# A change to a kernel

A Trainium2 kernel in raw Bass. Each change is traced through the code before it is run; then its result is given, and at the end why.

## The inputs

From the reference program:

~~~python
D_MODEL = 1024
BATCH = 1
SEQ = 1024
DEPTH = 2
DEC_BATCH = 8
DEC_SEQ = 4
PAST_LEN = 256
PAGE_SIZE = 128
N_A_LAYERS = DEPTH // 2
N_B_LAYERS = DEPTH - N_A_LAYERS
D_RNN = D_MODEL
N_LRU_BLOCKS = 8
LRU_BLOCK = D_RNN // N_LRU_BLOCKS
LRU_C = 8.0
CONV_A_WIDTH = 4
N_HEADS = 16
HEAD_DIM = D_MODEL // N_HEADS
D_FF = 3 * D_MODEL
CONV_F_WIDTH = 3
Q_BLOCK = 128
FORGET_BIAS_OFFSET = 3.0
RMS_EPS = 1e-6
kernel_name = "yoco_hawk_fox_convffn_step"
~~~

The reference program's inputs, by name, type and shape:

~~~text
x_prompt: float32 [1, 1024, 1024]
x_sample: float32 [8, 4, 1024]
cache_k: float32 [20, 128, 16, 64]
cache_v: float32 [20, 128, 16, 64]
cache_logf: float32 [20, 128, 16]
state_lru_h: float32 [1, 8, 1024]
state_lru_conv: float32 [1, 8, 3, 1024]
state_ffn_conv: float32 [2, 8, 2, 3072]
page_table: int32 [8, 2]
norm_a_g: float32 [1, 1024]
w_a_in: float32 [1, 1024, 2048]
conv_a_w: float32 [1, 4, 1024]
conv_a_b: float32 [1, 1024]
w_a_gate: float32 [1, 8, 128, 256]
b_a_gate: float32 [1, 8, 256]
lru_lambda: float32 [1, 1024]
w_a_out: float32 [1, 1024, 1024]
norm_f_g: float32 [2, 1024]
w_f_in: float32 [2, 1024, 6144]
conv_f_w: float32 [2, 3, 3072]
conv_f_b: float32 [2, 3072]
w_f_out: float32 [2, 3072, 1024]
norm_kv_g: float32 [1024]
w_kv: float32 [1024, 2064]
b_forget: float32 [16]
norm_b_g: float32 [1, 1024]
w_q: float32 [1, 1024, 1024]
w_o: float32 [1, 1024, 1024]
norm_out_g: float32 [1024]
~~~

## The kernel

This version passes the check below. Parts that the changes do not touch are left out, as marked.

~~~python
from contextlib import ExitStack
import numpy as np
import concourse.bass as bass
from concourse import mybir
F32 = mybir.dt.float32
F32R = mybir.dt.float32r
BF16 = mybir.dt.bfloat16
I32 = mybir.dt.int32
ALU = mybir.AluOpType
ACT = mybir.ActivationFunctionType
P = 128
D = 1024
KT = D // P
SEQ = 1024
DB, DS = 8, 4
NS = DB * DS
T = SEQ + NS
CH = T // 3
TAIL = SEQ - 2 * CH
NH, HD = 16, 64
NHP = NH // 2
PAST, PAGE = 256, 128
NPG = PAST // PAGE
# ... lines 24 to 27 left out
NQB = SEQ // P
# ... lines 29 to 34 left out
B_CONSTS = 6 + DB * NPG
# ... lines 36 to 43 left out
J_O = J_QKV + 3 * NHP
# ... lines 45 to 51 left out
PVS = 1 + NQB
def hybrid_step_kernel(nc, ins, outs):
    ctx = ExitStack()
    with ctx:
        base = (nc.sbuf_base + 31) // 32 * 32
        end = [base]
        def at(name, shape, dt, offset):
            return nc.alloc_sbuf_tensor_at(name, shape, dt, offset=offset)
# ... lines 60 to 64 left out
        def sem(name):
            return ctx.enter_context(nc.semaphore(name))
        o_x7 = end[0] + 4 * (KT - 1) * T
        X = at("X", [P, KT, T], F32, region(KT * T))
        o_x = region(2 * KT * T)
        end_x = o_x + 8 * KT * T
        XH = at("XH", [P, KT, T], F32R, o_x)
        XL = at("XL", [P, KT, T], F32R, o_x + 4 * KT * T)
# ... lines 73 to 79 left out
        RS = at("RS", [P, T], F32, region(T))
# ... lines 81 to 84 left out
        ident = at("ident", [P, P], F32, region(P))
        cvec = at("cvec", [P, 2], F32, region(8))
        ptab = at("ptab", [1, DB * NPG], I32, region(16))
# ... lines 88 to 93 left out
        RW = SEQ + WA - 1 + DB * (DS + WA - 1)
# ... lines 95 to 101 left out
        XCH = at("XCH", [P, T], F32R, o); o += 4 * T
# ... lines 103 to 107 left out
        SQ = [GR[:, 0, :], GR[:, 1, :], GI[:, 0, :], GI[:, 1, :], TM[:, 0, :], TM[:, 1, :], U[:, 0, :], U[:, 1, :]]
        aS = at("aS", [P, KT, DB, DS + 1], F32, o_c)
        bS = at("bS", [P, KT, DB, DS + 1], F32, o_c + 4 * 320)
        apar = at("apar", [P, KT, 8], F32, o_s)
        clam = at("clam", [P, KT, 2], F32, o_s + 4 * 64)
        cst = at("cst", [P, KT, DB, WA - 1], F32, o_s + 4 * 80)
        cop = at("cop", [P, KT, WA - 1], F32, o_s + 4 * 272)
        cos = at("cos", [P, KT, DB, WA - 1], F32, o_s + 4 * 296)
        hl = at("hl", [P, KT, 1 + DB], F32, o_c + 4 * 640)
        FYH = at("FYH", [P, FT, T], F32R, o_y)
        FYL = at("FYL", [P, FT, T], F32R, o_y + 4 * FT * T)
        GW = SEQ + WF - 1 + DB * (DS + WF - 1)
# ... lines 120 to 125 left out
        fst = at("fst", [P, FT, DB, WF - 1], F32, o_s + 4 * 24)
        fop = at("fop", [P, FT, WF - 1], F32, o_s + 4 * 120)
        fos = at("fos", [P, FT, DB, WF - 1], F32, o_s + 4 * 136)
# ... lines 129 to 131 left out
        QHL, KHH, KLL = [], [], []
        for h in range(2):
            QHL.append(at(f"QHL{h}", [P, SEQ], F32R, o)); o += 4 * SEQ
            KHH.append(at(f"KHH{h}", [P, SEQ], F32R, o)); o += 4 * SEQ
        KLL.append(at("KLL0", [P, SEQ], F32R, o)); o += 4 * SEQ
        KLL.append(at("KLL1", [P, SEQ], F32R, o_x7))
        KLL1_last = at("KLL1_last", [P, SEQ], F32R, o_y)
        NF_last = at("NF_last", [P, SEQ], F32, o_y + 4 * T)
        YO = at("YO", [P, KT, 2, T], F32R, o_y)
        YOH, YOL = YO[:, :, 0, :], YO[:, :, 1, :]
        VV = at("VV", [P, NQB, 4, HD], F32R, o); o += 8 * SEQ
        SB = at("SB", [P, 2, SEQ], F32, o); o += 8 * SEQ
        o_p = o
        PTH = [at("PTH", [P, NQB, 2, P], F32R, o_p), at("PTH_odd", [P, NQB // 2, 2, P], F32R, o_u)]
        PTL = [at("PTL", [P, NQB, 2, P], F32R, o_p + 8 * SEQ),
               at("PTL_odd", [P, NQB // 2, 2, P], F32R, o_u + 4 * SEQ)]
        VS = at("VS", [P, T], F32, o_p + 12 * SEQ)
        o += 12 * SEQ + 4 * T
        NF = at("NF", [P, SEQ], F32, o); o += 4 * SEQ
        DFc = at("DFc", [P, DK], F32, o); o += 4 * DK
        SEL = at("SEL", [P, 2 * NS], F32, o); o += 8 * NS
        QD = at("QD", [P, DB, 2, DS], F32, o); o += 8 * NS
        assert o <= end_y
        CC = at("CC", [P, DB, PAST], F32, o_u)
        QXd = at("QXd", [P, DB, DB * 2 * DS + 2 * DS], F32, o_c)
# ... lines 157 to 163 stand in the diff
        LP = at("LP", [P, NPG, DB, NH], F32, o_p + 12 * DK)
        LNX = at("LNX", [NS, DB, NH], F32, o_p + 12 * DK + 4 * 256)
        ON16 = at("ON16", [NH, SEQ], F32, o_p + 12 * DK + 4 * 384)
        maskF = at("maskF", [P, P], F32, o_p + 8 * SEQ + 4 * 512)
        o_t = o_c + 4 * 864
        nmax = at("nmax", [P, UNITS], F32, o_t)
        lsum = at("lsum", [P, UNITS], F32, o_t + 4 * 32)
        linv = at("linv", [P, UNITS], F32, o_t + 4 * 64)
        bfg = at("bfg", [NH, 1], F32, o_t + 4 * 96)
        identB = at("identB", [P, P], BF16, o_t + 4 * 128)
        maskB = at("maskB", [P, P], BF16, o_t + 4 * 192)
        psum = ctx.enter_context(nc.psum_tensor("psum", [P, 8, 512], F32))
        def acc(slot):
            return psum[:, 3 * slot:3 * slot + 3, 0:CH]
        S_ps = psum[:, 0:2, :].rearrange("p a b -> p (a b)")
        O_ps = psum[:, 2, :]
        T_alt = psum[:, 3:5, :].rearrange("p a b -> p (a b)")
        T_ps = psum[:, 6:8, :].rearrange("p a b -> p (a b)")
        HALF = [slice(0, HD), slice(HD, P)]
        def t_unit(c, v):
            return T_alt if c == NHP - 1 and v % 2 else T_ps
        def v_place(c):
            return T_alt if c == NHP - 1 else T_ps
        def pt_buf(bufs, c, d):
            return bufs[d % 2 if c == NHP - 1 else 0]
        def pt_unit(bufs, c, v):
            return pt_buf(bufs, c, (v - 1) // 2)[:, 0:UNIT_OF[v][1] + 1, v % 2, :]
        def t_blocks(c, v):
            i = UNIT_OF[v][1]
# ... lines 193 to 198 stand in the diff
        gain_ld, ones_ld, const_ld, gw_ld = sem("gain_ld"), sem("ones_ld"), sem("const_ld"), sem("gw_ld")
        x_ld = [sem(f"x_ld{n}") for n in range(KT)]
        raw_ld = [sem("raw_ld0"), sem("raw_ld1")]
        w_gained, w_hi, w_ready = sem("w_gained"), sem("w_hi"), sem("w_ready")
        job_done, acc_read = sem("job_done"), sem("acc_read")
        x_hi, x_lo, sq_done, sq_sum = sem("x_hi"), sem("x_lo"), sem("sq_done"), sem("sq_sum")
        ms_done, sqrt_done, rstd_ready = sem("ms_done"), sem("sqrt_done"), sem("rstd_ready")
        gw_hi, gw_lo, lam_step = sem("gw_hi"), sem("gw_lo"), sem("lam_step")
        a_pad, a_win, a_rows, a_conv = sem("a_pad"), sem("a_win"), sem("a_rows"), sem("a_conv")
        xc_done, xc_hi, xc_lo = sem("xc_done"), sem("xc_hi"), sem("xc_lo")
        gate_mm, gate_rd = sem("gate_mm"), sem("gate_rd")
        tanh_done, a0_done, m_done, mm2_done = sem("tanh_done"), sem("a0_done"), sem("m_done"), sem("mm2_done")
        a_done, root_done, ix_done, b_done = sem("a_done"), sem("root_done"), sem("ix_done"), sem("b_done")
        scan_done, hs_done, h_dec = sem("scan_done"), sem("hs_done"), sem("h_dec")
        sq_acc, root_ready, rc_ready, rs_t = sem("sq_acc"), sem("root_ready"), sem("rc_ready"), sem("rs_t")
        col_done = sem("col_done")
        rs_act, rs_dve, x_free = sem("rs_act"), sem("rs_dve"), sem("x_free")
        br_gelu, y_done, y_hi, y_lo = sem("br_gelu"), sem("y_done"), sem("y_hi"), sem("y_lo")
        a_out = sem("a_out")
        f_pad, f_par, f_win, f_rows = sem("f_pad"), sem("f_par"), sem("f_win"), sem("f_rows")
        f_c1, f_c2, f_c3, f_gelu = sem("f_c1"), sem("f_c2"), sem("f_c3"), sem("f_gelu")
        h_done, h_hi, h_lo, f_out = sem("h_done"), sem("h_hi"), sem("h_lo"), sem("f_out")
        b_const, fg_one, fg_step, fg_act = sem("b_const"), sem("fg_one"), sem("fg_step"), sem("fg_act")
        lf_ready, lf_out, nf_out = sem("lf_ready"), sem("lf_out"), sem("nf_out")
        lnt, lnx, df_mm, df_rd, qx_zero = sem("lnt"), sem("lnx"), sem("df_mm"), sem("df_rd"), sem("qx_zero")
        nf_ld, sel_ld, mask_ready = sem("nf_ld"), sem("sel_ld"), sem("mask_ready")
        logits_seen, probs_seen = sem("logits_seen"), sem("probs_seen")
        cc_ld = [sem(f"cc_ld{b}") for b in range(DB)]
        q_hi, q_lo, k_hi, k_lo, qd_done = sem("q_hi"), sem("q_lo"), sem("k_hi"), sem("k_lo"), sem("qd_done")
# ... lines 228 to 233 stand in the diff
        yo_done, y_out = sem("yo_done"), sem("y_out")
        y_mm, y_evicted, y_squared, y_summed = sem("y_mm"), sem("y_evicted"), sem("y_squared"), sem("y_summed")
        y_col, y_root, y_rcol, y_rs = sem("y_col"), sem("y_root"), sem("y_rcol"), sem("y_rs")
        def wait(eng, s, v):
            if not isinstance(v, int) or v > 0:
                eng.wait_ge(s, v)
        def wait_apart(eng, s, v, seen):
            eng.wait_ge(s, v)
            if not isinstance(v, int):
                eng.sem_inc(seen, 1)
        def fixed(first, per, step):
            return (first + per * step, 0, 0) if isinstance(step, int) else (first, per, step)
        def shape_of(J):
            for f in (J_F0, J_F1):
                if f <= J < f + FSTEPS * FJ:
                    return (KT * P if (J - f) % FJ < 2 * FT else FT * P), False
            if J == J_FG:
                return KT * NH, True
            return KT * P, J_QKV <= J < J_O
        def load_weights(sp, src, first, per=0, step=0):
            first, per, step = fixed(first, per, step)
            J, par, (n, _) = first + per * step, first % 2, shape_of(first)
            wait(sp, w_ready, J - 1)
            sp.dma_start(WR[:, par, 0:n], src).then_inc(raw_ld[par], 16)
        def hi_weights(act, first, per=0, step=0):
# ... lines 259 to 267 left out
            nc.scalar.activation(WH[:, par, 0:n], WR[:, par, 0:n], ACT.Copy).then_inc(w_hi, 1)
# ... lines 269 to 276 left out
        def k_step(k, slot, wslot, xh, xl, nk, m=P):
            wh = WH[:, wslot, k * m:(k + 1) * m]
            wl = WL[:, wslot, k * m:(k + 1) * m]
            for w, x, part in ((wh, xh, 0), (wh, xl, 1), (wl, xh, 2)):
                for c in range(3):
                    mm = nc.tensor.matmul(psum[0:m, 3 * slot + c, 0:CH], w, x[:, k, c * CH:(c + 1) * CH],
                                          start=(k == 0 and part == 0), stop=(k == nk - 1 and part == 2),
                                          skip_group_check=True)
            return mm
        def job(pe, first, per, step, xh, xl, nk=KT, before_k=None, after_k=None, m=P, freed=None):
# ... lines 287 to 289 left out
            for k in range(nk):
                if before_k:
                    before_k(k)
                mm = k_step(k, par, par, xh, xl, nk, m)
                if k == nk - 1:
                    mm.then_inc(job_done, 1)
                elif freed is not None:
                    mm.then_inc(freed, 1)
# ... lines 298 to 301 left out
        def split_hi(act, p, d, ready, value, gain=None, split=True):
            act.wait_ge(ready, value)
            if split and gain is None:
                nc.scalar.activation(XH[:, d, :], X[:, d, :], ACT.Copy).then_inc(x_hi, 1)
            elif split:
                nc.scalar.activation(XH[:, d, :], X[:, d, :], ACT.Identity,
# ... lines 308 to 310 left out
            nc.scalar.activation(square_to(d), X[:, d, :], ACT.Square).then_inc(sq_done, 1)
        def split_lo(dve, p, d, gain=None):
            dve.wait_ge(x_hi, KT * p + d + 1)
            if gain is None:
                ins_ = nc.vector.tensor_tensor(XL[:, d, :], X[:, d, :], XH[:, d, :].bitcast(F32), ALU.subtract)
            else:
                ins_ = nc.vector.scalar_tensor_tensor(XL[:, d, :], X[:, d, :], gains[:, gain, d:d + 1],
# ... lines 318 to 347 left out
        def windows(x, start, rows):
            return x[:, start:start + DB * rows].rearrange("p (b r) -> p b r", r=rows)
        def scaled_in(dve, slot, buf, pad, rows):
# ... lines 351 to 355 left out
            return nc.vector.tensor_tensor(
                windows(buf, pad + SEQ, rows)[:, :, pad:rows],
                psum[:, 3 * slot + 2, TAIL:CH].rearrange("p (b r) -> p b r", r=DS),
                RS[:, SEQ:T].rearrange("p (b r) -> p b r", r=DS), ALU.mult)
# ... lines 360 to 363 left out
        def _(sp):
            for n in range(KT):
                sp.dma_start(X[:, n, :], ins["xT"][n]).then_inc(x_ld[n], 16)
# ... lines 367 to 371 left out
            sp.dma_start(ident[:, :], ins["ident"]).then_inc(ones_ld, 16)
# ... lines 373 to 380 left out
            for n in range(KT):
                sp.wait_ge(y_lo, n + 1)
                sp.dma_start(X[:, n, :], ins["xT"][n]).then_inc(x_ld[n], 16)
# ... lines 384 to 418 left out
            page = [sp.value_load(ptab[0:1, j:j + 1], min_val=0, max_val=ins["clf"].shape[0] - 1)
                    for j in range(DB * NPG)]
            for b in range(DB):
                for g in range(NPG):
                    sp.dma_start(LP[:, g, b, :], ins["clf"][page[NPG * b + g]]).then_inc(b_const, 16)
            sp.wait_ge(sq_sum, 7 * 2)
            def load_cache(name, hp):
                for b in range(DB):
                    for g in range(NPG):
                        sp.dma_start(CC[:, b, g * PAGE:(g + 1) * PAGE],
                                     ins[name][page[NPG * b + g], hp]).then_inc(cc_ld[b], 16)
# ... lines 430 to 439 left out
            def keys_twice(c, t, h):
                kll = KLL1_last if c == NHP - 1 and h == 1 else KLL[h]
                sp.wait_ge(k_hi, 2 * c + 1 + h + 4 * t)
                sp.dma_start(KHH[h][HALF[1 - h], :].bitcast(F32), KHH[h][HALF[h], :].bitcast(F32)
                             ).then_inc(kh_dup, 16)
                sp.wait_ge(k_lo, 2 * c + 1 + h + 4 * t)
                sp.dma_start(kll[HALF[1 - h], :].bitcast(F32), kll[HALF[h], :].bitcast(F32)
                             ).then_inc(kl_dup, 16)
            def pair(c, t):
                hp, u0, last = c + 2 * t, UNITS * c + 2 * UNITS * t, c == NHP - 1
# ... lines 450 to 459 left out
                if not last:
                    sp.dma_start(SEL[:, :], ins["sel"][hp + 1]).then_inc(sel_ld, 16)
                    load_weights(sp, ins["wqkv"][hp + 1, 2], J_QKV + 3 * c + 5, 6, t)
                    sp.wait_ge(pv_done, PVS * c + 1 + 2 * PVS * t)
                    load_cache("ck", hp + 1)
                keys_twice(c, t, 1)
                if last:
                    sp.wait_ge(k_out, 16 * NHP)
# ... lines 468 to 471 left out
                if c == NHP - 2:
# ... lines 473 to 487 left out
            for c, (a, b) in enumerate(YCHUNKS):
                for d in range(0, KT, 2):
                    sp.wait_ge(yo_done, KT * c + d + 2)
                    sp.dma_start(outs["y"][d:d + 2, :, a:b].rearrange("d p t -> p d t"),
                                 X[:, d:d + 2, a:b]).then_inc(y_out, 16)
            sp.wait_ge(y_out, 16 * len(YCHUNKS) * KT // 2)
            sp.wait_ge(f_out, 64 * FSTEPS)
            sp.wait_ge(k_out, 16 * NHP)
            sp.wait_ge(v_out, 16 * NHP)
            sp.wait_ge(lf_out, 16)
        @block.gpsimd
        def _(pool):
# ... lines 500 to 503 left out
            def conv_rows(n):
                wait(pool, xc_done, 2 * (n - 1))
                nc.gpsimd.tensor_copy(windows(RB[:, n % 2, :], WA - 1 + SEQ, DS + WA - 1)[:, :, 0:WA - 1],
# ... lines 507 to 509 left out
            for n in range(KT):
                pool.wait_ge(acc_read, rec_job(n) + 1)
                nc.gpsimd.tensor_copy(cop[:, n, :], RB[:, n % 2, SEQ:SEQ + WA - 1]).then_inc(a_rows, 1)
                nc.gpsimd.tensor_copy(cos[:, n, :, :],
                                      windows(RB[:, n % 2, :], WA - 1 + SEQ, DS + WA - 1)[:, :, DS:]
                                      ).then_inc(a_rows, 1)
                if n + 2 < KT:
                    conv_rows(n + 2)
            sum_squares(pool, 1)
            pool.wait_ge(job_done, J_F0)
            nc.gpsimd.memset(GB[:, 0:WF - 1], 0.0).then_inc(f_pad, 1)
            def gain(first, per=0, t=0):
                par, (n, _) = first % 2, shape_of(first)
                w = WR[:, par, 0:n].rearrange("p (k m) -> p k m", k=KT)
                g = gains[:, 3 if first >= J_QKV and (first - J_QKV) % 3 == 0 else 2, :]
                pool.wait_ge(raw_ld[par], 16 * (first // 2 + 1 + per // 2 * t))
                nc.gpsimd.tensor_tensor(w, w, g.unsqueeze(2).to_broadcast([P, KT, n // KT]),
                                        ALU.mult).then_inc(w_gained, 1)
            for d in range(1, KT):
                if d >= KT - 2:
                    gain(J_FG + d - (KT - 2))
                add_square(pool, 2, d)
            gain(J_QKV + 1)
            nc.gpsimd.memset(ON16[:, :], 1.0).then_inc(fg_one, 1)
            pool.wait_ge(b_const, 16 * B_CONSTS)
            pool.wait_ge(ones_ld, 48)
            nc.gpsimd.tensor_copy(identB[:, :], ident[:, :]).then_inc(mask_ready, 1)
            nc.gpsimd.tensor_copy(maskB[:, :], maskF[:, :]).then_inc(mask_ready, 1)
# ... lines 538 to 543 stand in the diff
            over_pairs(pool, pair)
            sum_squares(pool, 3)
            pool.wait_ge(job_done, J_F1)
            nc.gpsimd.memset(GB[:, 0:WF - 1], 0.0).then_inc(f_pad, 1)
        @block.scalar
        def _(act):
            act.wait_ge(a_pad, 1)
            nc.scalar.activation(rcol[:, 9:10], rcol[:, 10:11], ACT.Sqrt).then_inc(root_ready, 1)
            act.wait_ge(gain_ld, 16)
            for d in range(KT):
                act.wait_ge(x_ld[d], 16)
                nc.scalar.activation(YH[:, d, :], X[:, d, :], ACT.Identity,
                                     scale=gains[:, 0, d:d + 1]).then_inc(x_hi, 1)
                nc.scalar.activation(SQ[d], X[:, d, :], ACT.Square).then_inc(sq_done, 1)
                if d < 2:
                    hi_weights(act, d)
            act.wait_ge(gw_ld, 16)
            nc.scalar.activation(GWH[:, :, :], GWR[:, :, :], ACT.Copy).then_inc(gw_hi, 1)
            act.wait_ge(ones_ld, 48)
            for func, n in ((ACT.Exp, 1), (ACT.Ln, 2)):
                act.wait_ge(lam_step, n)
                nc.scalar.activation(clam[:, :, 0], clam[:, :, 0], func,
                                     bias=(0.0 if func == ACT.Exp else cvec[:, 1:2])).then_inc(lam_step, 1)
            nc.scalar.activation(rcol[:, 11:12], rcol[:, 10:11], ACT.Sqrt).then_inc(root_ready, 1)
            act.wait_ge(col_done, 1)
# ... lines 569 to 572 left out
            nc.scalar.activation(RS[:, 512:SEQ], psum[:, 6, :], ACT.Copy).then_inc(rs_act, 1)
            def conv_hi(n):
                act.wait_ge(xc_done, 2 * (n + 1))
                wait(act, gate_mm, 3 * n)
                nc.scalar.activation(XCH[:, :], XC[:, n % 2, 0:T], ACT.Copy).then_inc(xc_hi, 1)
# ... lines 578 to 593 left out
            def coefficients(n, weights=None):
# ... lines 595 to 601 left out
                nc.scalar.activation(aS[:, n, :, 1:], TM[:, n % 2, SEQ:T].rearrange("p (b r) -> p b r", r=DS),
# ... lines 603 to 608 left out
            def y_split_hi(n):
# ... lines 610 to 614 left out
                nc.scalar.activation(YH[:, n, :], X[:, n, :], ACT.Copy).then_inc(y_hi, 1)
# ... lines 616 to 654 left out
            def conv_rows(f):
                nc.scalar.activation(windows(GB[:, :], WF - 1 + SEQ, DS + WF - 1)[:, :, 0:WF - 1],
                                     fst[:, f, :, :], ACT.Copy).then_inc(f_win, 1)
            def ffn(L, step, last):
# ... lines 659 to 661 left out
                for j in range(FJ):
# ... lines 663 to 665 left out
                    if j < 2 * FT and j % 2 == 0:
# ... lines 667 to 671 left out
                        nc.scalar.activation(fop[:, f, :], GB[:, SEQ:SEQ + WF - 1], ACT.Copy).then_inc(f_rows, 1)
                        nc.scalar.activation(fos[:, f, :, :],
                                             windows(GB[:, :], WF - 1 + SEQ, DS + WF - 1)[:, :, DS:],
                                             ACT.Copy).then_inc(f_rows, 1)
                        if f + 1 < FT:
                            conv_rows(f + 1)
                    elif j < 2 * FT:
                        act.wait_ge(h_done, F + 1)
                        nc.scalar.activation(FYH[:, f, :], U[:, f % 2, :], ACT.Copy).then_inc(h_hi, 1)
# ... lines 681 to 700 left out
            def queries_hi(c, t, h):
# ... lines 702 to 704 left out
                nc.scalar.activation(QHL[h][HALF[h], :], QS[HALF[h], 0:SEQ], ACT.Copy).then_inc(q_hi, 1)
            def keys_hi(c, t, h):
# ... lines 707 to 710 left out
                nc.scalar.activation(KHH[h][HALF[h], :], KS[HALF[h], 0:SEQ], ACT.Copy).then_inc(k_hi, 1)
            def values_hi(c, t):
                wait(act, pv_done, PVS * c + 2 * PVS * t)
                act.wait_ge(v_t, 1 + 2 * c + 4 * t)
                nc.scalar.activation(VV[:, :, 1:3, :],
                                     v_place(c)[:, 0:SEQ].rearrange("p (a h d) -> p a h d", h=2, d=HD),
                                     ACT.Copy).then_inc(v_hi, 1)
                act.wait_ge(v_t, 2 + 2 * c + 4 * t)
                nc.scalar.activation(VN[:, :], O_ps[0:NS, 0:P], ACT.Copy).then_inc(vn_rd, 1)
            def pair(c, t):
                hp, u0 = c + 2 * t, UNITS * c + 2 * UNITS * t
                def jq(r):
                    return J_QKV + 3 * c + r, 6, t
                if c == 0:
                    queries_hi(0, 0, 0)
                    keys_hi(0, 0, 0)
                for v in range(UNITS + 3):
                    if v == 2:
                        queries_hi(c, t, 1)
                    if v == 3:
                        keys_hi(c, t, 1)
                    if v == Q_SLOT and c < NHP - 1:
                        queries_hi(c + 1, t, 0)
                    if v == K_SLOT and c < NHP - 1:
                        keys_hi(c + 1, t, 0)
                    if v < UNITS:
                        rows, n = (2 * NS, DK) if v == 0 else (P, P * (UNIT_OF[v][1] + 1))
                        act.wait_ge(s_read, u0 + v + 1)
                        nc.scalar.activation(SB[0:rows, v % 2, 0:n], SB[0:rows, v % 2, 0:n], ACT.Exp,
                                             bias=nmax[0:rows, v:v + 1], scale=-1.0,
                                             accum_out=lsum[0:rows, v:v + 1]).then_inc(e_done, 1)
                    if v == 0:
                        values_hi(c, t)
# ... lines 744 to 761 stand in the diff
                    elif v >= 5 and v % 2:
                        d = (v - 5) // 2
                        h = UNIT_OF[2 * d + 2][0]
                        act.wait_ge(pv_done, PVS * c + d + 2 + 2 * PVS * t)
                        nc.scalar.activation(out_double(d, hp), o_double(d)[HALF[1 - h], :],
                                             ACT.Copy).then_inc(o_half, 1)
                    if v in SPLIT_SLOTS and c < NHP - 1:
                        hi_weights(act, *jq(4 + SPLIT_SLOTS.index(v)))
                    if c == NHP - 1 and v == UNITS - 1:
                        act.wait_ge(qk_done, UNITS * NHP)
                        act.wait_ge(k_out, 16 * NHP)
                        o_split_hi(0)
                    if c == NHP - 1 and v == UNITS:
                        o_split_hi(1)
            def o_split_hi(d):
                nc.scalar.activation(YO[:, d, 0, :], X[:, d, :], ACT.Copy).then_inc(o_hi, 1)
            over_pairs(act, pair)
            o_split_hi(2)
            act.wait_ge(pv_done, PVS * NHP)
            act.wait_ge(v_out, 16 * NHP)
            for d in range(3, KT - 1):
                o_split_hi(d)
            act.wait_ge(o_half, PVS * NHP)
            act.wait_ge(o_read, NQB * NHP)
            o_split_hi(KT - 1)
# ... lines 787 to 802 left out
            for c, (a, b) in enumerate(YCHUNKS):
                act.wait_ge(y_evicted, c + 1)
                act.wait_ge(sq_sum, 7 * 3 + 5)
                nc.scalar.activation(U[:, 1, a:b], X[:, KT - 1, a:b], ACT.Square).then_inc(y_squared, 1)
# ... lines 807 to 811 left out
        def _(pe):
            def stream_ready(p):
                return lambda k: pe.wait_ge(x_lo, KT * p + k + 1)
            def gate_chunk(n, c):
# ... lines 816 to 822 left out
                cols = slice(c * CH, (c + 1) * CH)
                for g in range(2):
                    wh, wl = GWH[:, n, g * P:(g + 1) * P], GWL[:, n, g * P:(g + 1) * P]
                    nc.tensor.matmul(psum[:, 6 + g, 0:CH], wh, XCH[:, cols], start=True, stop=False)
                    nc.tensor.matmul(psum[:, 6 + g, 0:CH], wh, XCL[:, cols], start=False, stop=False)
                    mm = nc.tensor.matmul(psum[:, 6 + g, 0:CH], wl, XCH[:, cols], start=False, stop=True)
                mm.then_inc(gate_mm, 1)
# ... lines 830 to 838 left out
            for i in range(9):
                m = min(P, T - P * i)
                mm = nc.tensor.matmul(psum[0:m, 6, i:i + 1], SQ[0][:, P * i:P * i + m], ones[:, 0:1],
                                      start=(i == 0), stop=(i == 8), skip_group_check=True)
            mm.then_inc(col_done, 1)
            k_step(KT - 1, 0, 0, YH, YL, KT).then_inc(job_done, 1)
            pe.wait_ge(rc_ready, 1)
            for i in range(8):
                mm = nc.tensor.transpose(psum[:, 7 - i // 4, P * (i % 4):P * (i % 4 + 1)],
                                         rcol[:, i:i + 1].to_broadcast([P, P]), ident[:, :])
                if i % 4 == 3:
                    mm.then_inc(rs_t, 1)
            nc.tensor.transpose(psum[:, 2, CH:CH + NS], rcol[0:NS, 8:9].to_broadcast([NS, P]),
                                ident[0:NS, 0:NS]).then_inc(rs_t, 1)
# ... lines 853 to 895 left out
            nc.tensor.transpose(psum[0:NS, 7, 0:NH], VS[0:NH, SEQ:T], ident[0:NH, 0:NH]).then_inc(lnt, 1)
# ... lines 897 to 904 left out
            nc.tensor.matmul(S_ps[:, 0:DK], LNX[:, :, :].rearrange("p b h -> p (b h)"), CN[:, :],
                             start=False, stop=True).then_inc(df_mm, 1)
            def pair(c, t):
                u0, last = UNITS * c + 2 * UNITS * t, c == NHP - 1
                steps = [] if last else [(r, k) for r in range(3) for k in range(KT)]
                def project():
# ... lines 911 to 917 left out
                    mm = k_step(k, 1, first % 2, XH, XL, KT)
                    if k == KT - 1:
                        mm.then_inc(job_done, 1)
                def values():
                    pe.wait_ge(acc_read, J_QKV + 3 * c + 3 + 6 * t)
                    wait(pe, pt_lo, (UNITS - 1) * (c + 2 * t))
                    for kb in range(NQB):
                        mm = nc.tensor.transpose(v_place(c)[:, P * kb:P * (kb + 1)], VS[:, P * kb:P * (kb + 1)],
                                                 ident[:, :])
                    mm.then_inc(v_t, 1)
                    wait(pe, o_half, PVS * c + 2 * PVS * t)
                    wait(pe, o_read, NQB * c + 2 * NQB * t)
                    nc.tensor.transpose(O_ps[0:NS, 0:P], VS[:, SEQ:T], ident[:, :]).then_inc(v_t, 1)
                def logits(v):
                    if v > 0 or c > 0:
                        pe.wait_ge(s_read, u0 + v)
                    if v == 0:
# ... lines 935 to 939 left out
                        for b in range(DB):
                            pe.wait_ge(cc_ld[b], 32 * (2 * c + 1) + 128 * t)
                            nc.tensor.matmul(S_ps[0:2 * NS, 0:PAST], QX[:, b, :], CC[:, b, :],
# ... lines 943 to 954 left out
                    q, n = slice(P * i, P * (i + 1)), P * (i + 1)
# ... lines 956 to 961 left out
                    nc.tensor.matmul(S_ps[:, n - P:n], identB[:, :], maskB[:, :], start=False, stop=True,
                                     skip_group_check=True).then_inc(qk_done, 1)
                def turn(v):
                    to = t_unit(c, v)
                    if v == (1 if last else 0):
                        pe.wait_ge(v_lo, c + 1 + 2 * t)
                    if v == 0:
                        wait_apart(pe, p_norm, u0 + v + 1, probs_seen)
                        for g in range(2):
                            nc.tensor.transpose(to[:, 2 * NS * g:2 * NS * (g + 1)],
                                                SB[0:2 * NS, 0, PAGE * g:PAGE * (g + 1)],
                                                ident[0:2 * NS, 0:2 * NS])
                        nc.tensor.transpose(to[0:NS, 4 * NS:6 * NS], SB[0:2 * NS, 0, PAST:DK],
                                            ident[0:2 * NS, 0:2 * NS]).then_inc(t_done, 1)
                        return
                    other = v - 2 if last else v - 1
                    if other == 0:
                        pe.wait_ge(pt_hi, u0 + 1)
                    elif other > 0:
                        pe.wait_ge(pt_lo, (UNITS - 1) * c + other + 2 * (UNITS - 1) * t)
                    pe.wait_ge(p_norm, u0 + v + 1)
                    for kb in range(UNIT_OF[v][1] + 1):
                        mm = nc.tensor.transpose(to[:, P * kb:P * (kb + 1)],
                                                 SB[:, v % 2, P * kb:P * (kb + 1)], ident[:, :])
                    mm.then_inc(t_done, 1)
# ... lines 987 to 1003 stand in the diff
                    pe.wait_ge(pt_lo, (UNITS - 1) * c + v + 2 * (UNITS - 1) * t)
                    if d == 0:
                        pe.wait_ge(o_half, PVS * c + 1 + 2 * PVS * t)
                    wait(pe, o_read, NQB * c + d + 2 * NQB * t if c or d else 0)
                    for kb in range(i + 2):
                        b = 0 if kb <= i else 1
                        vv = VV[:, kb, 2 * h:2 * h + 2, :].rearrange("p a d -> p (a d)")
                        for y, part in ((pt_buf(PTH, c, d), 0), (pt_buf(PTL, c, d), 1)):
                            mm = nc.tensor.matmul(o_double(d)[:, P * b:2 * P], vv,
                                                  y[:, kb, b:2, :].rearrange("p a q -> p (a q)"),
                                                  start=(kb == 0 and part == 0), stop=(kb == i + 1 and part == 1),
                                                  skip_group_check=True)
                    mm.then_inc(pv_done, 1)
                if last:
                    logits(0)
                    values()
                    logits(1)
                    for v in range(1, UNITS + 2):
                        if v + 1 < UNITS:
                            logits(v + 1)
                        if v == 2:
# ... lines 1025 to 1030 stand in the diff
                            pe.wait_ge(pt_lo, (UNITS - 1) * NHP - 1)
                            o_k_step(0)
                        if v >= 4 and v % 2 == 0:
                            product((v - 4) // 2)
                    return
                for v in range(UNITS + 2):
                    if v < UNITS:
                        logits(v)
                    if v == 0:
                        values()
                    for _ in range(KSTEPS[v]):
                        project()
                    if v == 2:
                        decode_product()
                    elif v >= 4 and v % 2 == 0:
# ... lines 1046 to 1051 stand in the diff
            over_pairs(pe, pair)
            for k in range(1, KT):
                mm = o_k_step(k)
            mm.then_inc(job_done, 1)
            for d in range(1, KT):
                job(pe, J_O + d, 0, 0, YOH, YOL)
            ffn_layer(1)
            J, par = J_END - 1, (J_END - 1) % 2
            def y_columns(c):
                pe.wait_ge(y_summed, c + 1)
                a, b = YCHUNKS[c]
                tiles = range(a // P, (b + P - 1) // P)
                for i in tiles:
                    m = min(P, b - P * i)
                    mm = nc.tensor.matmul(psum[0:m, 6 + c % 2, i:i + 1], RS[:, P * i:P * i + m], ones[:, 0:1],
                                          start=(i == tiles[0]), stop=(i == tiles[-1]), skip_group_check=True)
                mm.then_inc(y_col, 1)
            def y_spread(c):
                pe.wait_ge(y_rcol, c + 1)
                a, b = YCHUNKS[c]
                for i in range(a // P, (b + P - 1) // P):
                    m = min(P, b - P * i)
                    mm = nc.tensor.transpose(psum[:, 3 * (1 - par) + c, P * i - a:P * i - a + m],
                                             rcol[0:m, i:i + 1].to_broadcast([m, P]), ident[0:m, 0:m])
                mm.then_inc(y_rs, 1)
            pe.wait_ge(w_ready, J + 1)
            pe.wait_ge(acc_read, J - 1)
            for c, (a, b) in enumerate(YCHUNKS):
                for k in range(FT):
                    wh, wl = WH[:, par, k * P:(k + 1) * P], WL[:, par, k * P:(k + 1) * P]
                    for w, h, part in ((wh, FYH, 0), (wh, FYL, 1), (wl, FYH, 2)):
                        mm = nc.tensor.matmul(psum[:, 3 * par + c, 0:b - a], w, h[:, k, a:b],
                                              start=(k == 0 and part == 0), stop=(k == FT - 1 and part == 2),
                                              skip_group_check=True)
                    if k == FT - 1:
                        mm.then_inc(y_mm, 1)
# ... lines 1088 to 1095 left out
        def _(dve):
            for d in range(KT):
                dve.wait_ge(x_hi, d + 1)
                nc.vector.scalar_tensor_tensor(YL[:, d, :], X[:, d, :], gains[:, 0, d:d + 1],
# ... lines 1100 to 1127 left out
            def rec_in(n):
# ... lines 1129 to 1132 left out
                scaled_in(dve, J % 2, RB[:, b, :], WA - 1, DS + WA - 1).then_inc(acc_read, 1)
                lo_weights(dve, J + 2)
            def conv(n):
# ... lines 1136 to 1152 left out
                nc.vector.scalar_tensor_tensor(
                    XC[:, b, SEQ:T].rearrange("p (b r) -> p b r", r=DS),
                    windows(RB[:, b, :], SEQ + 3, DS + 3)[:, :, 0:DS], apar[:, n, 0:1],
                    windows(XC[:, b, :], SEQ + 3, DS + 3)[:, :, 0:DS],
# ... lines 1157 to 1179 left out
            def state(n):
# ... lines 1181 to 1184 left out
                nc.vector.tensor_tensor(bS[:, n, :, 1:], GI[:, b, SEQ:T].rearrange("p (b r) -> p b r", r=DS),
                                        GR[:, b, SEQ:T].rearrange("p (b r) -> p b r", r=DS), ALU.mult).then_inc(b_done, 1)
                dve.wait_ge(a_done, 2 * (n + 1))
                dve.wait_ge(b_done, 2 * (n + 1))
                nc.vector.tensor_tensor_scan(X[:, n, 0:SEQ], TM[:, b, 0:SEQ], GI[:, b, 0:SEQ], 0.0,
# ... lines 1190 to 1193 left out
                nc.vector.tensor_copy(hl[:, n, 0:1], X[:, n, SEQ - 1:SEQ]).then_inc(h_dec, 1)
                dve.wait_ge(hs_done, n + 1)
                nc.vector.tensor_copy(hl[:, n, 1:], bS[:, n, :, DS]).then_inc(h_dec, 1)
            def branch_y(n):
# ... lines 1198 to 1200 left out
                nc.vector.tensor_tensor(X[:, n, 0:SEQ], U[:, b, 0:SEQ], X[:, n, 0:SEQ], ALU.mult).then_inc(y_done, 1)
                nc.vector.tensor_tensor(X[:, n, SEQ:T].rearrange("p (b r) -> p b r", r=DS),
                                        U[:, b, SEQ:T].rearrange("p (b r) -> p b r", r=DS),
                                        bS[:, n, :, 1:], ALU.mult).then_inc(y_done, 1)
            def y_split_lo(n):
                dve.wait_ge(y_hi, n + 1)
                nc.vector.tensor_tensor(YL[:, n, :], X[:, n, :], YH[:, n, :].bitcast(F32),
# ... lines 1208 to 1245 left out
            for d in range(KT):
# ... lines 1247 to 1249 left out
                nc.vector.tensor_tensor(thirds(X[:, d, :]), acc(J % 2), thirds(X[:, d, :]),
# ... lines 1251 to 1254 left out
            def ffn(L, step, last):
# ... lines 1256 to 1265 left out
                for j in range(FJ - (last and L == 1)):
# ... lines 1267 to 1269 left out
                    if j < 2 * FT and j % 2 == 0:
                        wait(dve, f_rows, 2 * F)
                        scaled_in(dve, slot, GB, WF - 1, DS + WF - 1).then_inc(acc_read, 1)
# ... lines 1273 to 1287 left out
                        nc.vector.scalar_tensor_tensor(
                            CB[:, c, SEQ:T].rearrange("p (b r) -> p b r", r=DS),
                            windows(GB[:, :], SEQ + 2, DS + 2)[:, :, 0:DS], fpar[:, f, 0:1],
                            windows(CB[:, c, :], SEQ + 2, DS + 2)[:, :, 0:DS],
# ... lines 1292 to 1302 left out
                    else:
                        d = j - 2 * FT
                        nc.vector.tensor_tensor(thirds(X[:, d, :]), acc(slot), thirds(X[:, d, :]),
# ... lines 1306 to 1349 left out
            nc.vector.tensor_copy(LNX[:, :, :], psum[0:NS, 7, 0:NH].unsqueeze(1).to_broadcast([NS, DB, NH])
# ... lines 1351 to 1358 left out
            dve.wait_ge(df_mm, 1)
# ... lines 1360 to 1362 left out
            def decode_queries(c, t):
                wait(dve, qk_done, UNITS * (c - 1) + 1 + 2 * UNITS * t if c else 0)
                for h in range(2):
                    q = QS[HALF[h], SEQ:T].rearrange("p (b j) -> p b j", j=DS)
                    nc.vector.tensor_copy(QXd[HALF[h], :, DS * h:DS * (h + 1)], q).then_inc(qd_done, 1)
                    nc.vector.tensor_copy(QD[HALF[h], :, h, :], q).then_inc(qd_done, 1)
            def queries_lo(c, t, h):
                dve.wait_ge(q_hi, 2 * c + 1 + h + 4 * t)
                nc.vector.tensor_tensor(QHL[h][HALF[1 - h], :], QS[HALF[h], 0:SEQ],
                                        QHL[h][HALF[h], :].bitcast(F32), ALU.subtract).then_inc(q_lo, 1)
            def keys_lo(c, t, h):
# ... lines 1374 to 1376 left out
                if c == NHP - 1 and h == 1:
                    dve.wait_ge(q_lo, 2 * NHP)
                    dve.wait_ge(qd_done, 4 * NHP)
                kll = KLL1_last if c == NHP - 1 and h == 1 else KLL[h]
                nc.vector.tensor_tensor(kll[HALF[h], :], KS[HALF[h], 0:SEQ],
                                        KHH[h][HALF[h], :].bitcast(F32), ALU.subtract).then_inc(k_lo, 1)
# ... lines 1383 to 1387 left out
            def add_halves(c, t, d):
                h = UNIT_OF[2 * d + 2][0]
                x = out_double(d, c + 2 * t)
                dve.wait_ge(o_half, PVS * c + d + 2 + 2 * PVS * t)
                nc.vector.tensor_tensor(x, o_double(d)[HALF[h], :], x, ALU.add).then_inc(o_read, 1)
            def pair(c, t):
# ... lines 1394 to 1401 left out
                def maximum(v):
                    rows, n = (2 * NS, DK) if v == 0 else (P, P * (UNIT_OF[v][1] + 1))
                    bias = DM if v == 0 else NF_last if c == NHP - 1 and v > NQB else NF
# ... lines 1405 to 1418 left out
                def probs_lo(v):
                    if v == 1:
                        dve.wait_ge(v_out, 16 * (c + 1) + 32 * t)
                    dve.wait_ge(pt_hi, u0 + v + 1)
# ... lines 1423 to 1429 left out
                if c == NHP - 1:
# ... lines 1431 to 1473 left out
            def o_split_lo(d):
                dve.wait_ge(o_hi, d + 1)
                nc.vector.tensor_tensor(YO[:, d, 1, :], X[:, d, :], YO[:, d, 0, :].bitcast(F32),
# ... lines 1477 to 1481 left out
            for d in range(KT):
                dve.wait_ge(job_done, J_O + d + 1)
                nc.vector.tensor_tensor(thirds(X[:, d, :]), acc((J_O + d) % 2), thirds(XH[:, d, :].bitcast(F32)),
# ... lines 1485 to 1487 left out
                nc.vector.tensor_tensor(X[:, d, :], X[:, d, :], XL[:, d, :].bitcast(F32),
# ... lines 1489 to 1495 left out
            def y_evict(c):
                a, b = YCHUNKS[c]
                dve.wait_ge(y_mm, c + 1)
                nc.vector.tensor_tensor(X[:, KT - 1, a:b], psum[:, 3 * par + c, 0:b - a], X[:, KT - 1, a:b],
# ... lines 1500 to 1508 left out
            def y_scale(c, tiles):
# ... lines 1510 to 1512 left out
                for d in tiles:
                    nc.vector.scalar_tensor_tensor(X[:, d, a:b], X[:, d, a:b], gains[:, 5, d:d + 1],
# ... lines 1515 to 1530 left out
def over_pairs(eng, pair):
    pair(0, 0)
    with eng.Fori(0, (NHP - 4) // 2) as t:
        pair(1, t)
        pair(2, t)
    for c in range(NHP - 3, NHP):
        pair(c, 0)
def _constants():
    keys, t = np.arange(PAST), np.arange(PAGE)
    first = np.where(t[:, None] <= keys[None, :], -1.0 / SCALE, 0.0)
    second = np.where(t[:, None] + PAGE <= keys[None, :], -1.0 / SCALE, 0.0)
    new = np.full((PAGE, NS), -1.0 / SCALE)
    b, j = np.arange(NS) // DS, np.arange(NS) % DS
    own = (b[:, None] == b[None, :]) & (j[:, None] <= j[None, :])
    cn = np.concatenate([np.zeros((NS, PAST)), np.where(own, -1.0 / SCALE, 0.0)], axis=1)
    rb, rj = np.arange(2 * NS) // (2 * DS), np.arange(2 * NS) % DS
# ... lines 1547 to 1549 left out
    rh = np.arange(2 * NS) // DS % 2
    sel = np.stack([(row[:, None] // NH == rb[None, :]) & (row[:, None] % NH == 2 * hp + rh[None, :])
                    for hp in range(NHP)])
    q = np.arange(P)
    f = np.float32
    return {
        "ones": np.full((P, P), 1.0 / D, f), "ident": np.eye(P, dtype=f),
# ... lines 1557 to 1567 left out
def kernel(x_prompt, x_sample, cache_k, cache_v, cache_logf, state_lru_h, state_lru_conv, state_ffn_conv,
# ... lines 1569 to 1582 left out
    arrays = {
# ... lines 1584 to 1593 left out
        "h0": c(np.pad(_vec(a["state_lru_h"][0]).transpose(0, 2, 1)[..., None], ((0, 0),) * 3 + ((0, DS),))),
# ... lines 1595 to 1597 left out
        "fst": c(a["state_ffn_conv"].reshape(2, DB, WF - 1, FSTEPS, FT, P).transpose(0, 3, 5, 4, 1, 2)),
# ... lines 1599 to 1606 left out
        "ck": c(a["cache_k"].reshape(n_phys, PAGE, NHP, P).transpose(0, 2, 3, 1)),
        "cv": c(a["cache_v"].reshape(n_phys, PAGE, NHP, P).transpose(0, 2, 1, 3)),
        **_constants(),
    }
    out_shapes = {
        "y": (KT, P, T), "k": (NHP, P, T), "v": (NHP, P, T), "logf": (NH, T), "hlast": (P, KT, 1 + DB),
        "conv_p": (P, KT, WA - 1), "conv_s": (P, KT, DB, WA - 1),
        "ffn_p": (2, FSTEPS, P, FT, WF - 1), "ffn_s": (2, FSTEPS, P, FT, DB, WF - 1),
# ... lines 1615 to 1628 left out
    h = o["hlast"].transpose(2, 1, 0).reshape(1 + DB, D)
    return (
        yp.reshape(1, SEQ, D), ys.reshape(DB, DS, D),
# ... lines 1632 to 1634 left out
        ks.reshape(DB, DS, *heads), vs.reshape(DB, DS, *heads), c(o["logf"][:, SEQ:].T).reshape(DB, DS, NH),
        c(h[None, 1:]), c(o["conv_s"].transpose(2, 3, 1, 0)).reshape(1, DB, WA - 1, D),
        c(o["ffn_s"].transpose(0, 4, 5, 1, 3, 2)).reshape(2, DB, WF - 1, DF),
    )
~~~

## The check

Each version is built for the chip and then run in the instruction-level simulator with its race detector on. The run must end, and the outputs must be finite and agree with the reference within bounds. A version can fail by a data race, a semaphore race, a deadlock, NaN or inf, wrong values, a read of memory that it has not written, or a refusal by the build. The simulator fills memory that was never written with NaN and refuses most reads of bytes that still belong to an earlier tile.

## Change 1, to the kernel above

~~~diff
--- before.py
+++ after.py
@@ -157,7 +157,10 @@
         QX = QXd[:, :, :].rearrange("p a b -> p (a b)")[:, 0:2 * NS * DB].rearrange("p (b c) -> p b c", b=DB)
         DM = at("DM", [2 * NS, DK], F32, o_c + 4 * 576)
         VN = at("VN", [NS, P], F32, o_p + 8 * SEQ)
-        PTD = at("PTD", [P, 3 * 2 * NS], F32, o_p + 8 * SEQ + 4 * P)
+        PTN = at("PTN", [NS, 2 * NS], F32, o_p + 8 * SEQ + 4 * P)
+        PTXd = [at(f"PTX{g}", [P, DB, 2 * NS + 2 * DS], F32, o_p + 4 * SEQ + 8 * NS * DB * g) for g in range(NPG)]
+        PTX = [y[:, :, :].rearrange("p a b -> p (a b)")[:, 0:2 * NS * DB].rearrange("p (b c) -> p b c", b=DB)
+               for y in PTXd]
         C0 = at("C0", [P, DK], F32, o_p)
         C1 = at("C1", [P, DK], F32, o_p + 4 * DK)
         CN = at("CN", [NS, DK], F32, o_p + 8 * DK)
@@ -193,6 +196,8 @@
             return t_unit(c, v)[:, 0:P * (i + 1)].rearrange("p (k q) -> p k q", q=P)
         def o_double(d):
             return O_ps[:, 2 * P * (d % 2):2 * P * (d % 2 + 1)]
+        def dec_home(c):
+            return X[0:2 * NS, c if c > NHP - 4 else KT - 2, 0:P]
         def out_double(d, hp):
             h, i = UNIT_OF[2 * d + 2]
             return X[HALF[h], hp, P * i:P * (i + 2)]
@@ -228,6 +233,7 @@
         v_t, v_hi, v_lo, vn_rd = sem("v_t"), sem("v_hi"), sem("v_lo"), sem("vn_rd")
         qk_done, s_read, e_done, rl_done = sem("qk_done"), sem("s_read"), sem("e_done"), sem("rl_done")
         p_norm, t_done, pt_hi, pt_lo = sem("p_norm"), sem("t_done"), sem("pt_hi"), sem("pt_lo")
+        ptx_zero, zero_seen, dec_out, dec_t = sem("ptx_zero"), sem("zero_seen"), sem("dec_out"), sem("dec_t")
         pv_done, o_half, o_read = sem("pv_done"), sem("o_half"), sem("o_read")
         k_out, v_out, kh_dup, kl_dup = sem("k_out"), sem("v_out"), sem("kh_dup"), sem("kl_dup")
         o_hi, o_lo, res_done = sem("o_hi"), sem("o_lo"), sem("res_done")
@@ -538,6 +544,12 @@
             gain(J_QKV + 2)
             gain(J_QKV + 3)
             def pair(c, t):
+                if c == 0:
+                    pool.wait_ge(df_mm, 1)
+                else:
+                    wait_apart(pool, pv_done, PVS * c - 1 + 2 * PVS * t, zero_seen)
+                for g in range(NPG):
+                    nc.gpsimd.memset(PTX[g], 0.0).then_inc(ptx_zero, 1)
                 for r in (4, 5, 6):
                     if J_QKV + 3 * c + r < J_O:
                         gain(J_QKV + 3 * c + r, 6, t)
@@ -744,18 +756,25 @@
                     if v == 1:
                         act.wait_ge(t_done, u0 + v)
                         T0 = t_unit(c, 0)
-                        nc.scalar.activation(PTD[:, 0:4 * NS], T0[:, 0:4 * NS], ACT.Copy)
-                        nc.scalar.activation(PTD[0:NS, 4 * NS:6 * NS], T0[0:NS, 4 * NS:6 * NS],
-                                             ACT.Copy).then_inc(pt_hi, 1)
+                        nc.scalar.activation(PTN[:, :], T0[0:NS, 4 * NS:6 * NS], ACT.Copy)
+                        act.wait_ge(ptx_zero, NPG * (c + 1) + 2 * NPG * t)
+                        for g in range(NPG):
+                            turned = nc.scalar.activation(
+                                PTXd[g][:, :, 0:2 * DS],
+                                T0[:, 2 * NS * g:2 * NS * (g + 1)].rearrange("p (b r) -> p b r", b=DB), ACT.Copy)
+                        turned.then_inc(pt_hi, 1)
                     elif 2 <= v <= UNITS:
                         act.wait_ge(t_done, u0 + v)
                         if v >= 4 and v % 2 == 0:
                             act.wait_ge(pv_done, PVS * c + v // 2 - (c == NHP - 1) + 2 * PVS * t)
                         nc.scalar.activation(pt_unit(PTH, c, v - 1), t_blocks(c, v - 1), ACT.Copy).then_inc(pt_hi, 1)
+                    if v == 2:
+                        act.wait_ge(pv_done, PVS * c + 1 + 2 * PVS * t)
+                        nc.scalar.activation(dec_home(c), O_ps[0:2 * NS, 0:P], ACT.Copy).then_inc(dec_out, 1)
                     if v == 3:
-                        act.wait_ge(pv_done, PVS * c + 1 + 2 * PVS * t)
+                        act.wait_ge(dec_t, c + 1 + 2 * t)
                         for h in range(2):
-                            o_d = O_ps[HALF[h], 0:2 * NS].rearrange("p (b h j) -> p b h j", h=2, j=DS)
+                            o_d = O_ps[HALF[h], P:P + 2 * NS].rearrange("p (b h j) -> p b h j", h=2, j=DS)
                             last_ = nc.scalar.activation(X[HALF[h], hp, SEQ:T].rearrange("p (b j) -> p b j", j=DS),
                                                          o_d[:, :, h, :], ACT.Copy)
                         last_.then_inc(o_half, 1)
@@ -987,17 +1006,20 @@
                 def decode_product():
                     pe.wait_ge(pt_hi, u0 + 1)
                     pe.wait_ge(vn_rd, c + 1 + 2 * t)
-                    nc.tensor.matmul(O_ps[:, 0:2 * NS], VN[:, :], PTD[0:NS, 4 * NS:6 * NS],
+                    nc.tensor.matmul(O_ps[0:2 * NS, 0:P], PTN[:, :], VN[:, :],
                                      start=True, stop=False, skip_group_check=True)
                     for b in range(DB):
                         pe.wait_ge(cc_ld[b], 32 * (2 * c + 2) + 128 * t)
                         for g in range(NPG):
-                            cols = slice(2 * NS * g + 2 * DS * b, 2 * NS * g + 2 * DS * (b + 1))
-                            mm = nc.tensor.matmul(O_ps[:, 2 * DS * b:2 * DS * (b + 1)],
-                                                  CC[:, b, PAGE * g:PAGE * (g + 1)], PTD[:, cols],
+                            mm = nc.tensor.matmul(O_ps[0:2 * NS, 0:P], PTX[g][:, b, :],
+                                                  CC[:, b, PAGE * g:PAGE * (g + 1)],
                                                   start=False, stop=(b == DB - 1 and g == NPG - 1),
                                                   skip_group_check=True)
                     mm.then_inc(pv_done, 1)
+                def decode_turn():
+                    wait_apart(pe, dec_out, c + 1 + 2 * t, probs_seen)
+                    nc.tensor.transpose(O_ps[:, P:P + 2 * NS], dec_home(c),
+                                        ident[0:2 * NS, 0:2 * NS]).then_inc(dec_t, 1)
                 def product(d):
                     v = 2 * d + 2
                     h, i = UNIT_OF[v]
@@ -1025,6 +1047,8 @@
                             decode_product()
                         if v <= UNITS:
                             turn(v - 1)
+                        if v == 3:
+                            decode_turn()
                         if v == UNITS + 1:
                             pe.wait_ge(w_ready, J_O + 1)
                             pe.wait_ge(acc_read, J_O)
@@ -1046,6 +1070,8 @@
                         product((v - 4) // 2)
                     if 1 <= v <= UNITS:
                         turn(v - 1)
+                    if v == 3:
+                        decode_turn()
             def o_k_step(k):
                 pe.wait_ge(o_lo, k + 1)
                 return k_step(k, J_O % 2, J_O % 2, YOH, YOL, KT)
~~~

### Trace

1. Hunks in order.
- Buffers: PTD goes. PTN [32,64] and PTX0/PTX1 [128,8,72] arrive at o_p+8704, o_p+4096 and o_p+6144.
- `dec_home(c)`: a [64,128] piece of X.
- Four semaphores: ptx_zero, zero_seen, dec_out, dec_t.
- Pool: zeroes PTX at the head of each pair.
- ACT: fills PTN and PTX at v=1, copies O_ps[0:64,0:128] to X at v=2, and reads O_ps[:,128:192] at v=3 after dec_t.
- PE: the decode product has its operands swapped; `decode_turn` is called at v=3 in both loops.

2. Shape and bytes of PTX. DB=8, NS=32, DS=4, so PTXd rows hold 72 elements. The view takes the first 512 elements as [8][64]. `PTXd[g][:, :, 0:2 * DS]` writes flat 72b..72b+7, which is row b, columns 8b..8b+7 of the view. For b=0 that is 0..7, for b=3 it is 216..223 = 64*3+24, and for b=7 it is 504..511, the end of the view. The result is block diagonal. The declared tensors are 2304 bytes at a 2048-byte pitch, so they overlap by 256 bytes. Does anything touch the overlap through PTX0? The memset and the writes stop at element 511, so no. PTX1's used part ends at o_p+8192, where VN starts, and VN ends at 8704, where PTN starts.

3. The arithmetic. T0 holds P transposed: columns 64g..64g+63 are b*8+h*4+j, with the keys of page g on partitions. `O_ps[0:2 * NS, 0:P], PTX[g][:, b, :], CC[:, b, PAGE * g:PAGE * (g + 1)]` contracts 128 keys, with 64 stationary columns and 128 moving. Row b*8+r receives only batch b, and the other rows receive zeros. `PTN[:, :], VN[:, :]` contracts 32 new tokens. The start flag is on the first matmul alone, with the same output region after it, so the accumulation is sound. Transposing the [64,128] copy gives dims on partitions and b,h,j on columns 128..191. ACT takes HALF[h] and the h columns, as the old reader did. Values agree.

4. PTX against PTH. PTH spans o_p..o_p+8192 with 1024 bytes per kb, so PTX sits on kb 4..7. Which units use these? UNIT_OF is left out, but PTH_odd has only four kb and `pt_buf` gives it every odd d of the last pair. product reads kb up to i+1, so odd d must have i of at most 2; with the doubles covering all blocks, even d must then carry the large ones. Product 7 therefore stays in kb 0..3.

5. Pool's zeroing against the previous pair. PVS=9. For pair 1 Pool waits for pv_done 8, that is decode plus products 0..6 of pair 0. For c=1, t=1 (pair 3) it is 8+18=26. For pair 7 it is 62. Product 6, the last user of kb 4..7, is done, and it had waited for pt_lo, so DVE's reads of PTH are done too. Units 15 and 16 touch only the lower half. The early wait value is safe.

6. First pair. Pool waits `df_mm` 1. The bytes 4096..8192 hold the tails of LP (3456..4480), LNX (4480..4992) and most of ON16 (4992..9088). LP and LNX feed the DF matmuls ending in df_mm. The Trainium skill states that matmuls complete in program order, so they are free. ON16 is written by Pool and read by forget-gate lines that are left out. The LNX copy and the transpose of VS stand at the end of that chain, but the place of the ON16 reader is not printed. This remains an unseen point, and no printed line shows a fault.

7. ACT at v=1. It waits t_done, copies PTN, then waits ptx_zero for 2(c+1)+4t: 2 for pair 0, 4 for pair 1, 8 for pair 3, 16 for pair 7. Pool gives two a pair, so this is exact. PTN lies on PTL kb 0, part 1. `values_hi` has already waited pv_done for all products of the earlier pair, which closes it. pt_hi still rises once.

8. Does unit 1's PTH write destroy PTX before the product reads it? At v=2 ACT writes `pt_unit(PTH, c, 1)` with large i before its own new pv_done wait. It first waits t_done u0+2, from turn(1). Both PE loops issue `decode_product()` ahead of turn(1) at v=2. Matmul completion order on PE then means that the product has finished reading. Closed by the order of those two calls.

9. O_ps, bank 2. The product waits vn_rd, after ACT's VN read. ACT's v=2 copy waits pv_done 9c+1. `decode_turn` waits dec_out before writing the bank. ACT's v=3 read waits dec_t. product(0) waits o_half 9c+1, from that read. Between them PE uses banks 0, 1, 3 to 5, 6 and 7. No bank collision.

10. dec_home. Pairs 0..4 use X[0:64,6,0:128]; pairs 5, 6 and 7 use their own tile. In pairs 0..4 hp is at most 4, so tile 6 carries no attention output. The stream values were split into XH/XL, which the residual later reads. Tile 7 also holds KLL1. In pair 7 KLL1_last is used, and pv_done 64 places the write after pair 6's logits on PE. Is dec_home overwritten too soon? out_double's writes come at v>=5 on ACT, after its dec_t wait at v=3, and DVE's adds follow o_half. They fully replace the scratch before o_split. The next pair's dec_home write also follows dec_t on ACT.

11. Deadlock. PE at v=3 does logits(3) or (4), turn(2), then waits dec_out. ACT's dec_out at v=2 needs t_done u0+2 and pv_done 9c+1, both issued by PE at v=2. ACT at v=3 needs t_done u0+3 from turn(2), placed before decode_turn, then dec_t. DVE's work for turn(2) needs pt_hi of unit 1, given before dec_out. No cycle there.

12. Pool's new wait delays the gains. In pair c Pool gains jobs 3c+4..3c+6. Pair c-1 projects 3c..3c+2 and splits up to 3c+3, all gained by then, so product 6 of pair c-1 needs nothing from the delayed gains. For pair 0, jobs up to J_QKV+3 are gained before the df_mm wait. No cycle.

13. Semaphores and operands. `probs_seen` and `zero_seen` are only incremented in the printed lines. dec_out and dec_t rise once per pair against c+1+2t. Pool writes SBUF only; ACT reads PSUM and writes F32 SBUF; the transposes take a [64,128] input with a 64x64 identity. All operands are legal. The `elif v >= 5` still hangs on `if v == 3`, so both new branches run.

14. Weighing. The riskiest access is PTX sharing bytes with PTH kb 4..7. It is closed ahead by the pv_done 9c-1 wait, given small odd doubles, and behind by decode_product preceding turn(1). The one open point is ON16's hidden reader in the first pair. The forecast is a pass.

Verdict before the run: it passes the check (chance of passing: 80 in 100).

### Result

The version passed the check. It also gave the right result on a Trainium2 chip.

## Why change 1 passed

A near version read memory that it had not written, or went out of bounds:

~~~text
RuntimeError: Attempt to read data for sbuf tensor PTX_118 (id: 75) accessed memory that's potentially conflicting with
  - PTX0_119 (line 59, 
~~~

From that version to this one:

~~~diff
--- before.py
+++ after.py
@@ -159,6 +159,7 @@
         VN = at("VN", [NS, P], F32, o_p + 8 * SEQ)
         PTN = at("PTN", [NS, 2 * NS], F32, o_p + 8 * SEQ + 4 * P)
-        PTX = at("PTX", [P, NPG, DB, 2 * NS], F32, o_p + 4 * SEQ)
         PTXd = [at(f"PTX{g}", [P, DB, 2 * NS + 2 * DS], F32, o_p + 4 * SEQ + 8 * NS * DB * g) for g in range(NPG)]
+        PTX = [y[:, :, :].rearrange("p a b -> p (a b)")[:, 0:2 * NS * DB].rearrange("p (b c) -> p b c", b=DB)
+               for y in PTXd]
         C0 = at("C0", [P, DK], F32, o_p)
         C1 = at("C1", [P, DK], F32, o_p + 4 * DK)
@@ -548,5 +549,6 @@
                 else:
                     wait_apart(pool, pv_done, PVS * c - 1 + 2 * PVS * t, zero_seen)
-                nc.gpsimd.memset(PTX[:, :, :, :], 0.0).then_inc(ptx_zero, 1)
+                for g in range(NPG):
+                    nc.gpsimd.memset(PTX[g], 0.0).then_inc(ptx_zero, 1)
                 for r in (4, 5, 6):
                     if J_QKV + 3 * c + r < J_O:
@@ -756,5 +758,5 @@
                         T0 = t_unit(c, 0)
                         nc.scalar.activation(PTN[:, :], T0[0:NS, 4 * NS:6 * NS], ACT.Copy)
-                        act.wait_ge(ptx_zero, c + 1 + 2 * t)
+                        act.wait_ge(ptx_zero, NPG * (c + 1) + 2 * NPG * t)
                         for g in range(NPG):
                             turned = nc.scalar.activation(
@@ -1010,5 +1012,5 @@
                         pe.wait_ge(cc_ld[b], 32 * (2 * c + 2) + 128 * t)
                         for g in range(NPG):
-                            mm = nc.tensor.matmul(O_ps[0:2 * NS, 0:P], PTX[:, g, b, :],
+                            mm = nc.tensor.matmul(O_ps[0:2 * NS, 0:P], PTX[g][:, b, :],
                                                   CC[:, b, PAGE * g:PAGE * (g + 1)],
                                                   start=False, stop=(b == DB - 1 and g == NPG - 1),
~~~

The easiest place to break was the block-diagonal operand itself. Pool zeroes it, ACT fills the diagonal through `PTXd[g][:, :, 0:2 * DS]` (72-element rows), and PE reads it in 64-element rows. Here `PTX = [y[:, :, :].rearrange(...)[:, 0:2 * NS * DB]...for y in PTXd]` makes the 64-element form a view of the same tensor, so zeroing, fill and matmul all go through PTX0 or PTX1.

In the near version `PTX = at("PTX", [P, NPG, DB, 2 * NS], ...)` was a second tensor laid on those bytes. Pool's memset went through PTX, ACT then wrote through PTX0, and PE's `PTX[:, g, b, :]` read bytes last written under another name. The printed part of the message names that pair, PTX_118 and PTX0_119. The deciding rule comes from the message and the check's own statement: most reads of bytes that belong to another tile are refused. Addresses and ordering (`ptx_zero`, then `pt_hi`) were alike in both, so that failure was probably the checker's alone; no chip run of the near version is shown.

The other risk, the bytes shared with PTH kb 4 to 7, is held before by Pool's `PVS * c - 1 + 2 * PVS * t` and after by `decode_product()` standing ahead of `turn(v - 1)`. The first relies on UNIT_OF, which is not printed.

The trace in hindsight. The forecast was right. Steps 5 and 8 decided it, closing the shared bytes on both sides, with step 2 for the layout. The recount agrees: 2304 bytes at a 2048-byte pitch, Pool waits of 8, 26 and 62, `ptx_zero` at 2, 4, 8 and 16.

Step 2 described the view but asked under which name bytes are touched only for the 256-byte overlap, not for the operand itself, the risk that the near version met. Steps 4 and 5 infer UNIT_OF, and step 12 infers the left-out SPLIT_SLOTS and projection lines. Step 6 left ON16's reader open; the clean run with the race detector settles that for the simulator, and the chip run gave the right result.

To carry over. When one buffer is filled in one row pitch and read in another, check that both forms are views of a single tensor; the simulator refuses most reads through one tensor of bytes last written through another, even with correct addresses and waits.
